# A change to a kernel

A Trainium2 kernel in Tile. Each change is traced through the code before it is run; then its result is given, and at the end why.

## The inputs

From the reference program:

~~~python
D_MODEL = 1024
BATCH = 1
SEQ = 512
DEPTH = 1
DEC_BATCH = 1
DEC_SEQ = 1024
PAST_LEN = 128
D_FF = 2816
MIX_WIDTH = D_MODEL
RG_WIDTH = D_MODEL // 4
RG_HEADS = 4
RG_BW = RG_WIDTH // RG_HEADS
RG_C = 8.0
CONV_W = 4
CONV_LEFT = 2
ATT_HEADS = 4
HEAD_DIM = D_MODEL // 16
ATT_WIDTH = ATT_HEADS * 2 * HEAD_DIM
F_WIDTH = MIX_WIDTH - RG_WIDTH - ATT_WIDTH
F_GROUPS = 4
F_GW = F_WIDTH // F_GROUPS
Q_BLOCK = 128
SPLITS = [RG_WIDTH, 2 * RG_WIDTH, 2 * RG_WIDTH + ATT_WIDTH, 2 * RG_WIDTH + 2 * ATT_WIDTH, 2 * RG_WIDTH + 3 * ATT_WIDTH]
V_OFF = 2 * RG_WIDTH + 2 * ATT_WIDTH
IN_WIDTH = 2 * RG_WIDTH + 3 * ATT_WIDTH + F_WIDTH
ALPHA = (2.0 * DEPTH) ** 0.25
BETA = (8.0 * DEPTH) ** -0.25
LN_EPS = 1e-5
NORM_EPS = 1e-5
kernel_name = 'hymba_rglru_diffattn_fnet_macaron_encoder'
~~~

The reference program's inputs, by name, type and shape:

~~~text
x_prompt: float32 [1, 512, 1024]
x_sample: float32 [1, 1024, 1024]
ln_g: float32 [1, 3, 1024]
ln_b: float32 [1, 3, 1024]
ffn1_wg: float32 [1, 1024, 2816]
ffn1_wu: float32 [1, 1024, 2816]
ffn1_wd: float32 [1, 2816, 1024]
ffn2_wg: float32 [1, 1024, 2816]
ffn2_wu: float32 [1, 1024, 2816]
ffn2_wd: float32 [1, 2816, 1024]
w_in: float32 [1, 1024, 2304]
conv_w: float32 [1, 4, 256]
conv_b: float32 [1, 256]
rg_wa: float32 [1, 2, 4, 64, 64]
rg_ba: float32 [1, 2, 256]
rg_wx: float32 [1, 2, 4, 64, 64]
rg_bx: float32 [1, 2, 256]
rg_lambda: float32 [1, 2, 256]
lambda_qk: float32 [1, 4, 64]
subln_g: float32 [1, 128]
w_out: float32 [1, 1024, 1024]
~~~

## The kernel

This version passes the check below.

~~~python
import math
from contextlib import ExitStack
import numpy as np
import concourse.bacc as bacc
import concourse.bass as bass
import concourse.tile as tile
from concourse import mybir
from concourse.bass_utils import run_bass_kernel_spmd
from concourse.masks import make_identity
dt = mybir.dt
F32, F32R, F16 = dt.float32, dt.float32r, dt.float16
AF = mybir.ActivationFunctionType
ALU = mybir.AluOpType
PSUM = bass.MemoryType.PSUM
DRAM = bass.MemoryType.DRAM
P = 128
D = 1024
KD = D // P
FF = 2816
CH = 512
SEQS = (512, 1024)
RG, HEADS, HD = 256, 4, 64
ATT = HEADS * 2 * HD
FW, FGW = 256, 64
ALPHA = 2.0 ** 0.25
EPS = 1e-5
LAM_INIT = 0.8 - 0.6 * math.exp(0.0)
OFF_Q, OFF_K, OFF_V, OFF_F = 2 * RG, 2 * RG + ATT, 2 * RG + 2 * ATT, 2 * RG + 3 * ATT
PASSES = ((0, 0), (0, 1), (1, 0))
DIST0 = 896
NCH, TPC = 3, CH // P
CHUNKS = ((0, 0), (1, 0), (1, CH))
SLOTS = {"xt": 3, "w": 5, "a": 14, "r": 2, "b": 3}
BANKS = {"mm": 4, "big": 2}
SQ_SCALE = 2.0 ** 64
def f32(ap):
    return ap.bitcast(F32)
class Kernel:
    def __init__(self, tc, ins, outs):
        self.tc, self.nc, self.ins, self.outs = tc, tc.nc, ins, outs
    def slot(self, tag, shape, dtype=F32):
        return self.pool.tile([P] + shape, dtype, tag=tag, name=tag, bufs=SLOTS[tag])
    def psum(self, tag, shape):
        return self.ps.tile([P] + shape, F32, tag=tag, name=tag, bufs=BANKS[tag])
    def tiny(self, tag, shape):
        return self.small.tile([P] + shape, F32, tag=tag, name=tag)
    def split(self, hi, lo, src):
        self.nc.scalar.copy(hi, src)
        self.nc.vector.tensor_sub(lo, src, f32(hi))
    def mm3(self, out, lhs, rhs, first, last):
        for n, (l, r) in enumerate(PASSES):
            self.nc.tensor.matmul(out, lhs(l), rhs(r), start=first and n == 0, stop=last and n == 2)
    def weights(self, src):
        _, a, b = src.shape
        raw = self.slot("r", [a, b])
        self.nc.sync.dma_start(raw, src)
        w = self.slot("w", [2, a, b], F32R)
        self.split(w[:, 0], w[:, 1], raw)
        return w
    def transposed(self, xt, col, x):
        ps = self.psum("big", [KD, P])
        for k in range(KD):
            self.nc.tensor.transpose(ps[:, k, :], x[:, k * P:(k + 1) * P], self.ident)
        self.split(xt[:, 0, :, col:col + P], xt[:, 1, :, col:col + P], ps)
    def load_rows(self, src, c):
        xs = []
        for t in range(TPC):
            x = self.slot("a", [D])
            self.nc.sync.dma_start(x, src[t * P:(t + 1) * P, :])
            xs.append(x)
        return xs
    def to_columns(self, rows):
        xt = self.slot("xt", [2, KD, CH], F32R)
        for t, x in enumerate(rows):
            self.transposed(xt, t * P, x)
        return xt
    def ln_params(self, i):
        p = self.slot("w", [2, D])
        for j, n in enumerate(("ln_g", "ln_b")):
            self.nc.sync.dma_start(p[:, j, :], self.ins[n][0][i:i + 1, :].to_broadcast([P, D]))
        return p
    def layer_norm(self, a, params, dst):
        nc = self.nc
        st = self.tiny("st", [2, 6])
        for i in range(2):
            nc.vector.bn_stats(st[:, i, :], a[:, i * CH:(i + 1) * CH])
        mv = self.tiny("mv", [2])
        nc.vector.bn_aggr(mv, st)
        rs = self.tiny("rs", [3])
        nc.vector.tensor_scalar_add(rs[:, 1:2], mv[:, 1:2], EPS / ALPHA ** 2)
        nc.gpsimd.tensor_tensor(rs[:, 0:1], rs[:, 1:2], self.mhalf[:, 0:1], op=ALU.pow)
        nc.vector.tensor_scalar(rs[:, 2:3], mv[:, 0:1], -1.0, rs[:, 0:1], op0=ALU.mult, op1=ALU.mult)
        nc.scalar.activation(a, a, AF.Identity, scale=rs[:, 0:1], bias=rs[:, 2:3])
        nc.vector.tensor_mul(a, a, params[:, 0, :])
        nc.gpsimd.tensor_add(a, a, params[:, 1, :])
        if dst is not None:
            nc.sync.dma_start(dst, a)
    def ffn(self, n, xts, accs, which, dsts, then):
        nc = self.nc
        wg, wu, wd = (self.ins[f"ffn{n}_{w}"][0] for w in ("wg", "wu", "wd"))
        def up(c, ws):
            pg, pu = self.psum("mm", [CH]), self.psum("mm", [CH])
            for pp, w in zip((pg, pu), ws):
                for k in range(KD):
                    self.mm3(pp, lambda l: w[:, l, k, :], lambda r: xts[c][:, r, k, :], k == 0, k == KD - 1)
            h = self.slot("b", [CH])
            nc.scalar.activation(h, pg, AF.Silu)
            nc.vector.tensor_mul(h, h, pu)
            ht = self.slot("a", [2, CH], F32R)
            self.split(ht[:, 0], ht[:, 1], h)
            return ht
        def down(c, ht, w):
            for t in range(TPC):
                pd = self.psum("big", [D])
                for dh in range(2):
                    sl = slice(dh * CH, (dh + 1) * CH)
                    self.mm3(pd[:, sl], lambda l: ht[:, l, t * P:(t + 1) * P], lambda r: w[:, r, 0, sl], True, True)
                nc.vector.scalar_tensor_tensor(accs[c][t], pd, 0.5 / ALPHA, accs[c][t], op0=ALU.mult, op1=ALU.add)
        C = len(dsts)
        for f0 in range(0, FF, P):
            ws = [self.weights(w[:, f0:f0 + P].rearrange("(k p) f -> p k f", p=P)) for w in (wg, wu)]
            w = self.weights(wd[f0:f0 + P, None, :])
            if f0 < FF - P:
                pending = None
                for c in range(C):
                    if callable(xts[c]):
                        xts[c] = xts[c]()
                    ht = up(c, ws)
                    if pending:
                        down(*pending, w)
                    pending = c, ht
                down(*pending, w)
            else:
                params = self.ln_params(which)
                for c in range(C):
                    down(c, up(c, ws), w)
                    for t in range(TPC):
                        self.layer_norm(accs[c][t], params, dsts[c][t * P:(t + 1) * P, :])
                    then(c)
    def project(self, xts):
        nc = self.nc
        w_in = self.ins["w_in"][0]
        def block(off):
            w = self.weights(w_in[:, off:off + P].rearrange("(k p) f -> p k f", p=P))
            for c in range(NCH):
                ps = self.psum("mm", [CH])
                for k in range(KD):
                    self.mm3(ps, lambda l: w[:, l, k, :], lambda r: xts[c][:, r, k, :], k == 0, k == KD - 1)
                q, c0 = CHUNKS[c]
                yield q, slice(c0, c0 + CH), ps
        def plain(name, off):
            for j in range(2):
                for q, sl, ps in block(off + j * P):
                    e = self.slot("b", [CH])
                    nc.scalar.copy(e, ps)
                    nc.sync.dma_start(self.scr[name, q][j, :, sl], e)
        plain("rx", 0)
        plain("rg", RG)
        for h in range(HEADS):
            sc = HD ** -0.5 * 2.0 ** (2 * (h + 1))
            for j, off in enumerate((OFF_Q, OFF_K)):
                for q, sl, ps in block(off + h * P):
                    e = [self.slot("b", [CH], F32R) for _ in range(2)]
                    if j == 0:
                        nc.scalar.mul(e[0], ps, sc)
                        nc.vector.scalar_tensor_tensor(e[1], ps, sc, f32(e[0]), op0=ALU.mult, op1=ALU.subtract)
                    else:
                        self.split(e[0], e[1], ps)
                    for l in range(2):
                        nc.sync.dma_start(f32(self.scr["qk", q, h, j])[l, :, sl], f32(e[l]))
        for j in range(2):
            off = OFF_V + j * 2 * P
            ws = [self.weights(w_in[i * CH:(i + 1) * CH, off:off + 2 * P].rearrange("(k p) f -> p k f", p=P)) for i in range(2)]
            for c in range(NCH):
                q, c0 = CHUNKS[c]
                for t in range(TPC):
                    ps = self.psum("mm", [CH])[:, :2 * P]
                    for k in range(KD):
                        self.mm3(ps, lambda l: xts[c][:, l, k, t * P:(t + 1) * P], lambda r: ws[k // 4][:, r, k % 4, :],
                                 k == 0, k == KD - 1)
                    e = self.slot("b", [2, 2 * P], F32R)
                    self.split(e[:, 0], e[:, 1], ps)
                    nc.sync.dma_start(f32(self.scr["v", q])[c0 // P + t, :, :, j * 2 * P:(j + 1) * 2 * P], f32(e))
        plain("f", OFF_F)
    def rglru_consts(self):
        nc, ins, c = self.nc, self.ins, self.consts
        self.cw = c.tile([P, 4, 2], F32, name="cw")
        self.cb = c.tile([P, 2], F32, name="cb")
        self.ba = c.tile([P, 2, 2, 2], F32, name="ba")
        v = c.tile([P, 6, 4], F32, name="softplus")
        lam = v[:, 5].rearrange("p (a b) -> p a b", a=2)
        for cb in range(2):
            s = slice(cb * P, (cb + 1) * P)
            nc.sync.dma_start(self.cw[:, :, cb], ins["conv_w"][0][:, s].rearrange("j p -> p j"))
            nc.sync.dma_start(self.cb[:, cb:cb + 1], ins["conv_b"][0][s, None])
            for g, n in enumerate(("rg_ba", "rg_bx")):
                nc.sync.dma_start(self.ba[:, :, g, cb], ins[n][0][:, s].rearrange("d p -> p d"))
            nc.sync.dma_start(lam[:, :, cb], ins["rg_lambda"][0][:, s].rearrange("d p -> p d"))
        l4, z, e, s2, poly = v[:, 5], v[:, 0], v[:, 1], v[:, 2], v[:, 3]
        nc.vector.tensor_scalar(z, l4, -1.0, None, op0=ALU.mult)
        nc.vector.tensor_tensor(e, z, l4, op=ALU.min)
        nc.scalar.activation(e, e, AF.Exp)
        nc.vector.tensor_scalar_add(s2, e, 2.0)
        nc.vector.reciprocal(s2, s2)
        nc.vector.tensor_mul(e, e, s2)
        nc.vector.tensor_mul(s2, e, e)
        nc.vector.memset(poly, 1.0 / 17)
        for k in range(15, 0, -2):
            nc.vector.tensor_mul(poly, poly, s2)
            nc.vector.tensor_scalar_add(poly, poly, 1.0 / k)
        nc.vector.tensor_mul(poly, poly, e)
        nc.vector.tensor_scalar(z, z, 0.0, None, op0=ALU.max)
        nc.vector.scalar_tensor_tensor(z, poly, 2.0, z, op0=ALU.mult, op1=ALU.add)
        self.cl = c.tile([P, 2, 2, 2], F32, name="cl")
        for j in range(2):
            nc.vector.tensor_scalar(self.cl[:, j].rearrange("p a b -> p (a b)"), z, (-8.0, 8.0)[j], None, op0=ALU.mult)
    def rglru_gates(self):
        nc = self.nc
        gw = [self.slot("a", [2, 2, 2, P], F32R) for _ in range(2)]
        raw = self.slot("r", [2, 2, 2, P])
        nc.vector.memset(raw, 0.0)
        for g, n in enumerate(("rg_wa", "rg_wx")):
            for hf in range(2):
                for d in range(2):
                    s = slice(hf * HD, (hf + 1) * HD)
                    nc.sync.dma_start(raw[s, d, g, :, s], self.ins[n][0][d, hf::2].rearrange("c i j -> i c j"))
        self.split(gw[0], gw[1], raw)
        return gw
    def rglru(self, q, S, gw):
        nc = self.nc
        nch = S // CH
        for cb in range(2):
            rx = self.slot("a", [S])
            nc.sync.dma_start(rx, self.scr["rx", q][cb])
            xc = self.slot("a", [S])
            nc.vector.tensor_scalar(xc, rx, self.cw[:, 2, cb:cb + 1], self.cb[:, cb:cb + 1], op0=ALU.mult, op1=ALU.add)
            for j, o in ((0, -2), (1, -1), (3, 1)):
                d, s = slice(max(0, -o), S - max(0, o)), slice(max(0, o), S + min(0, o))
                nc.vector.scalar_tensor_tensor(xc[:, d], rx[:, s], self.cw[:, j, cb:cb + 1], xc[:, d], op0=ALU.mult, op1=ALU.add)
            xs = []
            for c in range(nch):
                x = self.slot("a", [2, CH], F32R)
                self.split(x[:, 0], x[:, 1], xc[:, c * CH:(c + 1) * CH])
                xs.append(x)
            hs = []
            for d in range(2):
                gates = []
                for g in range(2):
                    o = self.slot("a", [S])
                    for c in range(nch):
                        ps = self.psum("mm", [CH])
                        self.mm3(ps, lambda l: gw[l][:, d, g, cb, :], lambda r: xs[c][:, r], True, True)
                        nc.scalar.activation(o[:, c * CH:(c + 1) * CH], ps, AF.Sigmoid, bias=self.ba[:, d, g, cb:cb + 1])
                    gates.append(o)
                r, i = gates
                a, m = self.slot("a", [S]), self.slot("a", [S])
                nc.scalar.activation(a, r, AF.Exp, scale=self.cl[:, 0, d, cb:cb + 1])
                nc.scalar.activation(r, r, AF.Tanh, scale=self.cl[:, 1, d, cb:cb + 1])
                nc.vector.tensor_mul(m, a, a)
                nc.vector.scalar_tensor_tensor(m, m, 1.0, r, op0=ALU.add, op1=ALU.mult)
                nc.scalar.activation(m, m, AF.Sqrt, scale=SQ_SCALE)
                nc.vector.scalar_tensor_tensor(i, i, SQ_SCALE ** -0.5, xc, op0=ALU.mult, op1=ALU.mult)
                nc.vector.tensor_mul(i, i, m)
                if d == 0:
                    nc.vector.tensor_tensor_scan(m, a, i, 0.0, op0=ALU.mult, op1=ALU.add)
                else:
                    nc.vector.tensor_tensor_scan(m[:, ::-1], a[:, ::-1], i[:, ::-1], 0.0, op0=ALU.mult, op1=ALU.add)
                hs.append(m)
            nc.vector.tensor_add(hs[0], hs[0], hs[1])
            g = self.slot("a", [S])
            nc.sync.dma_start(g, self.scr["rg", q][cb])
            nc.scalar.activation(g, g, AF.Gelu_apprx_tanh)
            nc.vector.tensor_mul(g, g, hs[0])
            for c in range(nch):
                sl = slice(c * CH, (c + 1) * CH)
                y = self.slot("a", [2, CH], F32R)
                self.split(y[:, 0], y[:, 1], g[:, sl])
                nc.sync.dma_start(f32(self.scr["y", q, cb])[:, :, sl].rearrange("a p s -> p a s"), f32(y))
    def attention_consts(self):
        nc, c = self.nc, self.consts
        lq = self.slot("b", [4, HD])
        nc.sync.dma_start(lq.rearrange("p a b -> p (a b)"),
                          self.ins["lambda_qk"][0].rearrange("a b -> (a b)")[None, :].to_broadcast([P, 4 * HD]))
        nc.vector.tensor_mul(lq[:, 0::2, :], lq[:, 0::2, :], lq[:, 1::2, :])
        self.lam = c.tile([P, 4], F32, name="lam")
        sm, self.nlam, self.subg = self.lam[:, 0:2], self.lam[:, 2:3], self.lam[:, 3:4]
        nc.vector.tensor_reduce(sm, lq[:, 0::2, :], axis=mybir.AxisListType.X, op=ALU.add)
        nc.scalar.activation(sm, sm, AF.Exp)
        nc.vector.tensor_sub(self.nlam, sm[:, 1:2], sm[:, 0:1])
        nc.vector.tensor_scalar_add(self.nlam, self.nlam, -LAM_INIT)
        nc.sync.dma_start(self.subg, self.ins["subln_g"][0][:, None])
        nc.vector.tensor_scalar(self.subg, self.subg, 1.0 - LAM_INIT, None, op0=ALU.mult)
    def distances(self):
        nc = self.nc
        t, d = (self.slot("a", [DIST0 + SEQS[1]], F16) for _ in range(2))
        nc.gpsimd.iota(t, pattern=[[-1, DIST0 + SEQS[1]]], base=DIST0, channel_multiplier=1, allow_small_or_imprecise_dtypes=True)
        nc.vector.scalar_tensor_tensor(d, t, -1.0, t, op0=ALU.mult, op1=ALU.min)
        return d
    def attention(self, q, S, h, dist):
        nc = self.nc
        NB, JQ = S // P, CH // P
        slope = 2.0 ** (-2 * (h + 1))
        pack = self.slot("xt", [8, S], F32R)
        qs, kd, vv = pack[:, 0:2], pack[:, 2:6].rearrange("p (a c) s -> p a c s", a=2), pack[:, 6:8].rearrange("p a (b e) -> p a b e", e=P)
        for i in range(2):
            s = slice(i * HD, (i + 1) * HD)
            nc.sync.dma_start(f32(qs[s]), f32(self.scr["qk", q, h, 0])[i].rearrange("(c p) s -> p c s", p=HD))
            for hl in range(2):
                nc.sync.dma_start(f32(kd[s, hl]), f32(self.scr["qk", q, h, 1])[hl].rearrange("(c p) s -> p c s", p=HD))
        for hl in range(2):
            nc.sync.dma_start(f32(vv[:, hl]), f32(self.scr["v", q])[:, :, hl, h * P:(h + 1) * P].rearrange("t p e -> p t e"))
        for qc in range(S // CH):
            wt = self.slot("xt", [2, NB, CH], F32R)
            zz = self.tiny("zz", [JQ, 2])
            for j in range(JQ):
                qb = qc * JQ + j
                sb = [self.slot("a", [S]) for _ in range(2)]
                mx = self.tiny("mx", [6])
                for c in range(2):
                    ps = self.psum("big", [S])
                    for kc in range(S // CH):
                        sl = slice(kc * CH, (kc + 1) * CH)
                        for hl in range(2):
                            nc.tensor.matmul(ps[:, sl], qs[:, c, qb * P:(qb + 1) * P], kd[:, hl, c, sl],
                                             start=hl == 0, stop=hl == 1)
                    x0 = DIST0 - P * qb
                    nc.vector.tensor_tensor_reduce(sb[c], ps, dist[:, x0:x0 + S], op0=ALU.add, op1=ALU.max,
                                                   scale=1.0, scalar=-3.0e38, accum_out=mx[:, c:c + 1])
                    nc.vector.tensor_scalar(mx[:, 2 + c:3 + c], mx[:, c:c + 1], -slope, None, op0=ALU.mult)
                    nc.scalar.activation(sb[c], sb[c], AF.Exp, scale=slope, bias=mx[:, 2 + c:3 + c],
                                         accum_out=zz[:, j, c:c + 1])
                nc.vector.reciprocal(mx[:, 4:5], zz[:, j, 1:2])
                nc.vector.tensor_scalar(mx[:, 5:6], mx[:, 4:5], zz[:, j, 0:1], self.nlam, op0=ALU.mult, op1=ALU.mult)
                nc.vector.scalar_tensor_tensor(sb[0], sb[1], mx[:, 5:6], sb[0], op0=ALU.mult, op1=ALU.add)
                ps = self.psum("big", [NB, P])
                for kb in range(NB):
                    nc.tensor.transpose(ps[:, kb, :], sb[0][:, kb * P:(kb + 1) * P], self.ident)
                sl = slice(j * P, (j + 1) * P)
                self.split(wt[:, 0, :, sl], wt[:, 1, :, sl], ps)
            po = self.psum("mm", [CH])
            for kb in range(NB):
                self.mm3(po, lambda l: vv[:, l, kb, :], lambda r: wt[:, r, kb, :], kb == 0, kb == NB - 1)
            o = self.slot("b", [CH])
            nc.scalar.copy(o, po)
            sq = self.slot("r", [CH])
            nc.gpsimd.tensor_mul(sq, o, o)
            pn = self.psum("mm", [CH])
            for j in range(JQ):
                nc.tensor.matmul(pn[:, j:j + 1], sq[:, j * P:(j + 1) * P], self.ones, start=True, stop=True)
            ms = self.tiny("ms", [2, JQ])
            nc.vector.scalar_tensor_tensor(ms[:, 0], zz[:, :, 0], EPS, zz[:, :, 0], op0=ALU.mult, op1=ALU.mult)
            nc.vector.scalar_tensor_tensor(ms[:, 0], pn[:, 0:JQ], 1.0 / P, ms[:, 0], op0=ALU.mult, op1=ALU.add)
            nc.gpsimd.tensor_tensor(ms[:, 1], ms[:, 0], self.mhalf[:, 0:JQ], op=ALU.pow)
            pb = self.psum("mm", [CH])
            for j in range(JQ):
                nc.tensor.transpose(pb[:, j * P:(j + 1) * P], ms[:, 1, j:j + 1].to_broadcast([P, P]), self.ident)
            nc.vector.scalar_tensor_tensor(o, o, self.subg, pb, op0=ALU.mult, op1=ALU.mult)
            y = [self.slot("b", [CH], F32R) for _ in range(2)]
            self.split(y[0], y[1], o)
            for l in range(2):
                nc.sync.dma_start(f32(self.scr["y", q, 2 + h])[l, :, qc * CH:(qc + 1) * CH], f32(y[l]))
    def fnet(self, q, S):
        nc = self.nc
        H = S // 2
        NS = H // P
        ct = self.slot("r", [2, 2 * P], F32R)
        nc.gpsimd.dma_start(ct, self.ins["chan"][q].rearrange("a p n -> p a n"))
        abs_ = []
        for cb in range(2):
            f, fp = self.slot("a", [S]), self.slot("a", [2, H])
            nc.sync.dma_start(f, self.scr["f", q][cb])
            nc.vector.tensor_add(fp[:, 0], f[:, :H], f[:, H:])
            nc.vector.tensor_sub(fp[:, 1], f[:, :H], f[:, H:])
            fs = self.slot("w", [2, 2, H], F32R)
            self.split(fs[:, 0], fs[:, 1], fp)
            ab = [self.slot("w", [NS, 2, 2 * P], F32R) for _ in range(2)]
            for s in range(NS):
                ps = self.psum("mm", [2, 2 * P])
                for m in range(2):
                    self.mm3(ps[:, m, :], lambda l: fs[:, l, m, s * P:(s + 1) * P], lambda r: ct[:, r, :], True, True)
                self.split(ab[0][:, s], ab[1][:, s], ps)
            abs_.append(ab)
        ys = [[self.slot("a", [S], F32R) for _ in range(2)] for _ in range(2)]
        tab = self.ins[f"dft{q}"]
        for m in range(2):
            pss = [self.psum("mm", [CH]) for _ in range(2)]
            for cs in range(2):
                for s in range(NS):
                    t = [self.slot("b", [H], F32R) for _ in range(2)]
                    for l in range(2):
                        nc.gpsimd.dma_start(t[l], tab[m, cs, l, s * P:(s + 1) * P, :])
                    for cb in range(2):
                        self.mm3(pss[cb][:, :H], lambda l: abs_[cb][l][:, s, m, cs * P:(cs + 1) * P], lambda r: t[r],
                                 cs == 0 and s == 0, cs == 1 and s == NS - 1)
            for cb in range(2):
                self.split(ys[cb][0][:, m::2], ys[cb][1][:, m::2], pss[cb][:, :H])
        for cb in range(2):
            for l in range(2):
                nc.sync.dma_start(f32(self.scr["y", q, 6 + cb])[l], f32(ys[cb][l]))
    def out_proj(self, c, src, dst, params):
        nc = self.nc
        w_out = self.ins["w_out"][0]
        q, c0 = CHUNKS[c]
        yt = self.slot("xt", [2, KD, CH], F32R)
        for e in range(KD):
            nc.sync.dma_start(f32(yt[:, :, e, :]), f32(self.scr["y", q, e])[:, :, c0:c0 + CH].rearrange("a p s -> p a s"))
        accs = self.load_rows(src, c)
        for dq in range(4):
            sl = slice(dq * 2 * P, (dq + 1) * 2 * P)
            ws = [self.weights(w_out[i * CH:(i + 1) * CH, sl].rearrange("(k p) f -> p k f", p=P)) for i in range(2)]
            for t in range(TPC):
                ps = self.psum("mm", [CH])[:, :2 * P]
                for e in range(KD):
                    self.mm3(ps, lambda l: yt[:, l, e, t * P:(t + 1) * P], lambda r: ws[e // 4][:, r, e % 4, :], e == 0, e == KD - 1)
                nc.vector.scalar_tensor_tensor(accs[t][:, sl], ps, 1.0 / ALPHA, accs[t][:, sl], op0=ALU.mult, op1=ALU.add)
                if dq == 3:
                    self.layer_norm(accs[t], params, None)
        return accs
    def run(self):
        tc, nc, ins = self.tc, self.nc, self.ins
        with ExitStack() as ctx:
            self.consts = c = ctx.enter_context(tc.tile_pool(name="consts", bufs=1))
            self.small = ctx.enter_context(tc.tile_pool(name="small", bufs=4))
            dram = ctx.enter_context(tc.tile_pool(name="dram", bufs=1, space=DRAM))
            self.ps = ctx.enter_context(tc.tile_pool(name="ps", bufs=1, space=PSUM))
            self.pool = ctx.enter_context(tc.tile_pool(name="slots", bufs=1))
            self.ident = c.tile([P, P], F32, name="ident")
            make_identity(nc, self.ident)
            self.mhalf = c.tile([P, 4], F32, name="mhalf")
            nc.vector.memset(self.mhalf, -0.5)
            self.ones = c.tile([P, 1], F32, name="ones")
            nc.vector.memset(self.ones, 1.0)
            self.scr = {}
            for q, S in enumerate(SEQS):
                for n in ("rx", "rg", "f"):
                    self.scr[n, q] = dram.tile([2, P, S], F32, name=f"{n}_{q}")
                for h in range(HEADS):
                    for j in range(2):
                        self.scr["qk", q, h, j] = dram.tile([2, P, S], F32R, name=f"qk{q}{h}{j}")
                self.scr["v", q] = dram.tile([S // P, P, 2, ATT], F32R, name=f"v_{q}")
                for e in range(KD):
                    self.scr["y", q, e] = dram.tile([2, P, S], F32R, name=f"y{q}{e}")
            x1 = [dram.tile([CH, D], F32, name=f"x1_{i}") for i in range(NCH)]
            xs = [(ins["x_prompt"], ins["x_sample"])[q][0][c0:c0 + CH, :] for q, c0 in CHUNKS]
            outs = [self.outs[q][0][c0:c0 + CH, :] for q, c0 in CHUNKS]
            self.rglru_consts()
            accs = [self.load_rows(x, i) for i, x in enumerate(xs)]
            xts = [lambda r=r: self.to_columns(r) for r in accs]
            nxt = {}
            def then(i):
                nxt[i] = self.to_columns(accs[i])
            self.ffn(1, xts, accs, 0, x1, then)
            self.project([nxt[i] for i in range(NCH)])
            gw = self.rglru_gates()
            for q, S in enumerate(SEQS):
                self.rglru(q, S, gw)
            self.attention_consts()
            dist = self.distances()
            for h in range(HEADS):
                self.attention(0, SEQS[0], h, dist)
            for q, S in enumerate(SEQS):
                self.fnet(q, S)
            accs = []
            for h in range(HEADS):
                self.attention(1, SEQS[1], h, dist)
                if h == 1:
                    params = self.ln_params(1)
                    accs.append(self.out_proj(0, x1[0], None, params))
            for i in range(1, NCH):
                accs.append(self.out_proj(i, x1[i], None, params))
            xts = [lambda r=r: self.to_columns(r) for r in accs]
            self.ffn(2, xts, accs, 2, outs, lambda i: None)
def _r12(x):
    b = np.asarray(x, np.float32).view(np.uint32).astype(np.uint64)
    b = (b + 0x7FF + ((b >> 12) & 1)) & 0xFFFFF000
    return b.astype(np.uint32).view(np.float32)
def _hi_lo(x):
    hi = _r12(x.astype(np.float32))
    return np.stack([hi, _r12(x - hi)])
def _tables():
    out = {}
    chan = []
    for q, S in enumerate(SEQS):
        s = np.arange(S // 2)[:, None]
        t = []
        for m in range(2):
            ang = 2 * np.pi * ((s * (2 * np.arange(S // 2)[None, :] + m)) % S) / S
            t.append(np.stack([_hi_lo(np.cos(ang)), _hi_lo(-np.sin(ang))]))
        out[f"dft{q}"] = np.ascontiguousarray(np.stack(t).astype(np.float32))
        c = np.arange(FGW)
        ang = 2 * np.pi * ((c[:, None] * c[None, :]) % FGW) / FGW
        m = np.zeros((P, 2, 2, FGW))
        for g in range(2):
            for i, w in enumerate((np.cos(ang), np.sin(ang))):
                m[g * FGW:(g + 1) * FGW, i, g, :] = w / math.sqrt(S * FGW)
        chan.append(_hi_lo(m.reshape(P, 2 * P)))
    out["chan"] = np.ascontiguousarray(np.stack(chan).astype(np.float32))
    return out
def kernel(**inputs):
    nc = bacc.Bacc("TRN2", target_bir_lowering=False, num_devices=1)
    arrays, ins = {}, {}
    for name, a in {**inputs, **_tables()}.items():
        a = np.ascontiguousarray(a)
        arrays[f"in_{name}"] = a
        ins[name] = nc.dram_tensor(f"in_{name}", a.shape, dt.from_np(a.dtype), kind="ExternalInput").ap()
    outs = [nc.dram_tensor(f"out_{i}", (1, S, D), F32, kind="ExternalOutput").ap() for i, S in enumerate(SEQS)]
    with tile.TileContext(nc) as tc:
        Kernel(tc, ins, outs).run()
    r = run_bass_kernel_spmd(nc, [arrays], core_ids=[0])
    return tuple(r.results[0][f"out_{i}"] for i in range(2))
~~~

## The check

Each version is built for the chip and then run in the instruction-level simulator with its race detector on. The run must end, and the outputs must be finite and agree with the reference within bounds. A version can fail by a data race, a semaphore race, a deadlock, NaN or inf, wrong values, a read of memory that it has not written, or a refusal by the build. The simulator fills memory that was never written with NaN and refuses most reads of bytes that still belong to an earlier tile. Tile gives a tile its slot at its first write; tiles of one tag take their slots in the order in which the code first writes them, while other ready work may be reordered; a deadlock over slots is found when the kernel is built. The race detector takes semaphore waits and drains, with what follows from them, as order. Queue order serves between TensorE's matmuls and transposes, except in the row-tile case below; on another engine it does not order a compute instruction's write after an earlier compute instruction's read, whatever the distance. It also counts as data races, when nothing orders them, two engines on one PSUM bank and 32-partition quadrant, reads included; two matmuls from different row tiles of one tiling mode into one bank and quadrant; and two Pool instructions in which different Q7 cores both read or both write the same 16 partitions, the cores being counted from each operand's start partition. A wait on an engine's compute instruction covers its earlier compute instructions. Most reads of SBUF or PSUM bytes last written under another tensor's name are refused, padding included.

## Change 1, to the kernel above

~~~diff
--- before.py
+++ after.py
@@ -1,5 +1,6 @@
 import math
 from contextlib import ExitStack
+from itertools import chain
 import numpy as np
 import concourse.bacc as bacc
 import concourse.bass as bass
@@ -31,10 +32,19 @@
 NCH, TPC = 3, CH // P
 CHUNKS = ((0, 0), (1, 0), (1, CH))
 SLOTS = {"xt": 3, "w": 5, "a": 14, "r": 2, "b": 3}
-BANKS = {"mm": 4, "big": 2}
+BANKS = {"big": 3, "mm": 2}
 SQ_SCALE = 2.0 ** 64
 def f32(ap):
     return ap.bitcast(F32)
+def run(steps):
+    for _ in steps:
+        pass
+def along(steps, others, after, each):
+    for n, _ in enumerate(steps):
+        if n >= after:
+            for _ in range(each):
+                next(others, None)
+    run(others)
 class Kernel:
     def __init__(self, tc, ins, outs):
         self.tc, self.nc, self.ins, self.outs = tc, tc.nc, ins, outs
@@ -99,13 +109,13 @@
         nc = self.nc
         wg, wu, wd = (self.ins[f"ffn{n}_{w}"][0] for w in ("wg", "wu", "wd"))
         def up(c, ws):
-            pg, pu = self.psum("mm", [CH]), self.psum("mm", [CH])
-            for pp, w in zip((pg, pu), ws):
+            ps = self.psum("big", [2, CH])
+            for i, w in enumerate(ws):
                 for k in range(KD):
-                    self.mm3(pp, lambda l: w[:, l, k, :], lambda r: xts[c][:, r, k, :], k == 0, k == KD - 1)
+                    self.mm3(ps[:, i, :], lambda l: w[:, l, k, :], lambda r: xts[c][:, r, k, :], k == 0, k == KD - 1)
             h = self.slot("b", [CH])
-            nc.scalar.activation(h, pg, AF.Silu)
-            nc.vector.tensor_mul(h, h, pu)
+            nc.scalar.activation(h, ps[:, 0, :], AF.Silu)
+            nc.vector.tensor_mul(h, h, ps[:, 1, :])
             ht = self.slot("a", [2, CH], F32R)
             self.split(ht[:, 0], ht[:, 1], h)
             return ht
@@ -143,7 +153,7 @@
         def block(off):
             w = self.weights(w_in[:, off:off + P].rearrange("(k p) f -> p k f", p=P))
             for c in range(NCH):
-                ps = self.psum("mm", [CH])
+                ps = self.psum("big", [CH])
                 for k in range(KD):
                     self.mm3(ps, lambda l: w[:, l, k, :], lambda r: xts[c][:, r, k, :], k == 0, k == KD - 1)
                 q, c0 = CHUNKS[c]
@@ -154,8 +164,9 @@
                     e = self.slot("b", [CH])
                     nc.scalar.copy(e, ps)
                     nc.sync.dma_start(self.scr[name, q][j, :, sl], e)
-        plain("rx", 0)
-        plain("rg", RG)
+                    yield
+        yield from plain("rx", 0)
+        yield from plain("rg", RG)
         for h in range(HEADS):
             sc = HD ** -0.5 * 2.0 ** (2 * (h + 1))
             for j, off in enumerate((OFF_Q, OFF_K)):
@@ -168,20 +179,22 @@
                         self.split(e[0], e[1], ps)
                     for l in range(2):
                         nc.sync.dma_start(f32(self.scr["qk", q, h, j])[l, :, sl], f32(e[l]))
+                    yield
         for j in range(2):
             off = OFF_V + j * 2 * P
             ws = [self.weights(w_in[i * CH:(i + 1) * CH, off:off + 2 * P].rearrange("(k p) f -> p k f", p=P)) for i in range(2)]
             for c in range(NCH):
                 q, c0 = CHUNKS[c]
                 for t in range(TPC):
-                    ps = self.psum("mm", [CH])[:, :2 * P]
+                    ps = self.psum("big", [2 * P])
                     for k in range(KD):
                         self.mm3(ps, lambda l: xts[c][:, l, k, t * P:(t + 1) * P], lambda r: ws[k // 4][:, r, k % 4, :],
                                  k == 0, k == KD - 1)
                     e = self.slot("b", [2, 2 * P], F32R)
                     self.split(e[:, 0], e[:, 1], ps)
                     nc.sync.dma_start(f32(self.scr["v", q])[c0 // P + t, :, :, j * 2 * P:(j + 1) * 2 * P], f32(e))
-        plain("f", OFF_F)
+                yield
+        yield from plain("f", OFF_F)
     def rglru_consts(self):
         nc, ins, c = self.nc, self.ins, self.consts
         self.cw = c.tile([P, 4, 2], F32, name="cw")
@@ -242,6 +255,7 @@
                 x = self.slot("a", [2, CH], F32R)
                 self.split(x[:, 0], x[:, 1], xc[:, c * CH:(c + 1) * CH])
                 xs.append(x)
+            yield
             hs = []
             for d in range(2):
                 gates = []
@@ -252,6 +266,7 @@
                         self.mm3(ps, lambda l: gw[l][:, d, g, cb, :], lambda r: xs[c][:, r], True, True)
                         nc.scalar.activation(o[:, c * CH:(c + 1) * CH], ps, AF.Sigmoid, bias=self.ba[:, d, g, cb:cb + 1])
                     gates.append(o)
+                    yield
                 r, i = gates
                 a, m = self.slot("a", [S]), self.slot("a", [S])
                 nc.scalar.activation(a, r, AF.Exp, scale=self.cl[:, 0, d, cb:cb + 1])
@@ -266,6 +281,7 @@
                 else:
                     nc.vector.tensor_tensor_scan(m[:, ::-1], a[:, ::-1], i[:, ::-1], 0.0, op0=ALU.mult, op1=ALU.add)
                 hs.append(m)
+                yield
             nc.vector.tensor_add(hs[0], hs[0], hs[1])
             g = self.slot("a", [S])
             nc.sync.dma_start(g, self.scr["rg", q][cb])
@@ -276,6 +292,7 @@
                 y = self.slot("a", [2, CH], F32R)
                 self.split(y[:, 0], y[:, 1], g[:, sl])
                 nc.sync.dma_start(f32(self.scr["y", q, cb])[:, :, sl].rearrange("a p s -> p a s"), f32(y))
+            yield
     def attention_consts(self):
         nc, c = self.nc, self.consts
         lq = self.slot("b", [4, HD])
@@ -296,47 +313,69 @@
         nc.gpsimd.iota(t, pattern=[[-1, DIST0 + SEQS[1]]], base=DIST0, channel_multiplier=1, allow_small_or_imprecise_dtypes=True)
         nc.vector.scalar_tensor_tensor(d, t, -1.0, t, op0=ALU.mult, op1=ALU.min)
         return d
-    def attention(self, q, S, h, dist):
-        nc = self.nc
-        NB, JQ = S // P, CH // P
-        slope = 2.0 ** (-2 * (h + 1))
-        pack = self.slot("xt", [8, S], F32R)
-        qs, kd, vv = pack[:, 0:2], pack[:, 2:6].rearrange("p (a c) s -> p a c s", a=2), pack[:, 6:8].rearrange("p a (b e) -> p a b e", e=P)
-        for i in range(2):
-            s = slice(i * HD, (i + 1) * HD)
-            nc.sync.dma_start(f32(qs[s]), f32(self.scr["qk", q, h, 0])[i].rearrange("(c p) s -> p c s", p=HD))
+    def attention(self, blocks, dist):
+        nc = self.nc
+        JQ = CH // P
+        def load(q, h):
+            S = SEQS[q]
+            pack = self.slot("xt", [8, S], F32R)
+            qs, kd = pack[:, 0:2], pack[:, 2:6].rearrange("p (a c) s -> p a c s", a=2)
+            vv = pack[:, 6:8].rearrange("p a (b e) -> p a b e", e=P)
+            for i in range(2):
+                s = slice(i * HD, (i + 1) * HD)
+                nc.sync.dma_start(f32(qs[s]), f32(self.scr["qk", q, h, 0])[i].rearrange("(c p) s -> p c s", p=HD))
+                for hl in range(2):
+                    nc.sync.dma_start(f32(kd[s, hl]), f32(self.scr["qk", q, h, 1])[hl].rearrange("(c p) s -> p c s", p=HD))
             for hl in range(2):
-                nc.sync.dma_start(f32(kd[s, hl]), f32(self.scr["qk", q, h, 1])[hl].rearrange("(c p) s -> p c s", p=HD))
-        for hl in range(2):
-            nc.sync.dma_start(f32(vv[:, hl]), f32(self.scr["v", q])[:, :, hl, h * P:(h + 1) * P].rearrange("t p e -> p t e"))
-        for qc in range(S // CH):
-            wt = self.slot("xt", [2, NB, CH], F32R)
-            zz = self.tiny("zz", [JQ, 2])
-            for j in range(JQ):
-                qb = qc * JQ + j
-                sb = [self.slot("a", [S]) for _ in range(2)]
-                mx = self.tiny("mx", [6])
-                for c in range(2):
-                    ps = self.psum("big", [S])
-                    for kc in range(S // CH):
-                        sl = slice(kc * CH, (kc + 1) * CH)
-                        for hl in range(2):
-                            nc.tensor.matmul(ps[:, sl], qs[:, c, qb * P:(qb + 1) * P], kd[:, hl, c, sl],
-                                             start=hl == 0, stop=hl == 1)
-                    x0 = DIST0 - P * qb
-                    nc.vector.tensor_tensor_reduce(sb[c], ps, dist[:, x0:x0 + S], op0=ALU.add, op1=ALU.max,
-                                                   scale=1.0, scalar=-3.0e38, accum_out=mx[:, c:c + 1])
-                    nc.vector.tensor_scalar(mx[:, 2 + c:3 + c], mx[:, c:c + 1], -slope, None, op0=ALU.mult)
-                    nc.scalar.activation(sb[c], sb[c], AF.Exp, scale=slope, bias=mx[:, 2 + c:3 + c],
-                                         accum_out=zz[:, j, c:c + 1])
-                nc.vector.reciprocal(mx[:, 4:5], zz[:, j, 1:2])
-                nc.vector.tensor_scalar(mx[:, 5:6], mx[:, 4:5], zz[:, j, 0:1], self.nlam, op0=ALU.mult, op1=ALU.mult)
-                nc.vector.scalar_tensor_tensor(sb[0], sb[1], mx[:, 5:6], sb[0], op0=ALU.mult, op1=ALU.add)
-                ps = self.psum("big", [NB, P])
-                for kb in range(NB):
-                    nc.tensor.transpose(ps[:, kb, :], sb[0][:, kb * P:(kb + 1) * P], self.ident)
-                sl = slice(j * P, (j + 1) * P)
-                self.split(wt[:, 0, :, sl], wt[:, 1, :, sl], ps)
+                nc.sync.dma_start(f32(vv[:, hl]), f32(self.scr["v", q])[:, :, hl, h * P:(h + 1) * P].rearrange("t p e -> p t e"))
+            return qs, kd, vv
+        packs, chunks = {}, {}
+        def scores(q, h, qb):
+            S = SEQS[q]
+            slope = 2.0 ** (-2 * (h + 1))
+            if qb == 0:
+                packs[q, h] = load(q, h)
+            qs, kd, _ = packs[q, h]
+            j = qb % JQ
+            if j == 0:
+                zz = self.tiny("zz", [JQ, 2])
+                chunks[q, h, qb // JQ] = [zz, None]
+            zz = chunks[q, h, qb // JQ][0]
+            sb = [self.slot("a", [S]) for _ in range(2)]
+            mx = self.tiny("mx", [6])
+            for c in range(2):
+                ps = self.psum("big", [S])
+                for kc in range(S // CH):
+                    sl = slice(kc * CH, (kc + 1) * CH)
+                    for hl in range(2):
+                        nc.tensor.matmul(ps[:, sl], qs[:, c, qb * P:(qb + 1) * P], kd[:, hl, c, sl],
+                                         start=hl == 0, stop=hl == 1)
+                x0 = DIST0 - P * qb
+                nc.vector.tensor_tensor_reduce(sb[c], ps, dist[:, x0:x0 + S], op0=ALU.add, op1=ALU.max,
+                                               scale=1.0, scalar=-3.0e38, accum_out=mx[:, c:c + 1])
+                nc.vector.tensor_scalar(mx[:, 2 + c:3 + c], mx[:, c:c + 1], -slope, None, op0=ALU.mult)
+                nc.scalar.activation(sb[c], sb[c], AF.Exp, scale=slope, bias=mx[:, 2 + c:3 + c],
+                                     accum_out=zz[:, j, c:c + 1])
+            return sb, mx
+        def weigh(q, h, qb, sb, mx):
+            NB, j = SEQS[q] // P, qb % JQ
+            chunk = chunks[q, h, qb // JQ]
+            zz = chunk[0]
+            if j == 0:
+                chunk[1] = self.slot("xt", [2, NB, CH], F32R)
+            wt = chunk[1]
+            nc.vector.reciprocal(mx[:, 4:5], zz[:, j, 1:2])
+            nc.vector.tensor_scalar(mx[:, 5:6], mx[:, 4:5], zz[:, j, 0:1], self.nlam, op0=ALU.mult, op1=ALU.mult)
+            nc.vector.scalar_tensor_tensor(sb[0], sb[1], mx[:, 5:6], sb[0], op0=ALU.mult, op1=ALU.add)
+            ps = self.psum("big", [NB, P])
+            for kb in range(NB):
+                nc.tensor.transpose(ps[:, kb, :], sb[0][:, kb * P:(kb + 1) * P], self.ident)
+            sl = slice(j * P, (j + 1) * P)
+            self.split(wt[:, 0, :, sl], wt[:, 1, :, sl], ps)
+        def values(q, h, qc):
+            NB = SEQS[q] // P
+            zz, wt = chunks.pop((q, h, qc))
+            vv = packs[q, h][2]
             po = self.psum("mm", [CH])
             for kb in range(NB):
                 self.mm3(po, lambda l: vv[:, l, kb, :], lambda r: wt[:, r, kb, :], kb == 0, kb == NB - 1)
@@ -359,6 +398,20 @@
             self.split(y[0], y[1], o)
             for l in range(2):
                 nc.sync.dma_start(f32(self.scr["y", q, 2 + h])[l, :, qc * CH:(qc + 1) * CH], f32(y[l]))
+        ahead, whole = scores(*blocks[0]), None
+        for n, block in enumerate(blocks):
+            now = ahead
+            if n + 1 < len(blocks):
+                ahead = scores(*blocks[n + 1])
+            if whole:
+                values(*whole)
+                whole = None
+            weigh(*block, *now)
+            q, h, qb = block
+            if qb % JQ == JQ - 1:
+                whole = q, h, qb // JQ
+            yield
+        values(*whole)
     def fnet(self, q, S):
         nc = self.nc
         H = S // 2
@@ -379,6 +432,7 @@
                 for m in range(2):
                     self.mm3(ps[:, m, :], lambda l: fs[:, l, m, s * P:(s + 1) * P], lambda r: ct[:, r, :], True, True)
                 self.split(ab[0][:, s], ab[1][:, s], ps)
+                yield
             abs_.append(ab)
         ys = [[self.slot("a", [S], F32R) for _ in range(2)] for _ in range(2)]
         tab = self.ins[f"dft{q}"]
@@ -392,30 +446,31 @@
                     for cb in range(2):
                         self.mm3(pss[cb][:, :H], lambda l: abs_[cb][l][:, s, m, cs * P:(cs + 1) * P], lambda r: t[r],
                                  cs == 0 and s == 0, cs == 1 and s == NS - 1)
+                    yield
             for cb in range(2):
                 self.split(ys[cb][0][:, m::2], ys[cb][1][:, m::2], pss[cb][:, :H])
         for cb in range(2):
             for l in range(2):
                 nc.sync.dma_start(f32(self.scr["y", q, 6 + cb])[l], f32(ys[cb][l]))
-    def out_proj(self, c, src, dst, params):
+    def out_proj(self, c, src, params, accs):
         nc = self.nc
         w_out = self.ins["w_out"][0]
         q, c0 = CHUNKS[c]
         yt = self.slot("xt", [2, KD, CH], F32R)
         for e in range(KD):
             nc.sync.dma_start(f32(yt[:, :, e, :]), f32(self.scr["y", q, e])[:, :, c0:c0 + CH].rearrange("a p s -> p a s"))
-        accs = self.load_rows(src, c)
+        accs += self.load_rows(src, c)
         for dq in range(4):
             sl = slice(dq * 2 * P, (dq + 1) * 2 * P)
             ws = [self.weights(w_out[i * CH:(i + 1) * CH, sl].rearrange("(k p) f -> p k f", p=P)) for i in range(2)]
             for t in range(TPC):
-                ps = self.psum("mm", [CH])[:, :2 * P]
+                ps = self.psum("mm", [2 * P])
                 for e in range(KD):
                     self.mm3(ps, lambda l: yt[:, l, e, t * P:(t + 1) * P], lambda r: ws[e // 4][:, r, e % 4, :], e == 0, e == KD - 1)
                 nc.vector.scalar_tensor_tensor(accs[t][:, sl], ps, 1.0 / ALPHA, accs[t][:, sl], op0=ALU.mult, op1=ALU.add)
                 if dq == 3:
                     self.layer_norm(accs[t], params, None)
-        return accs
+                yield
     def run(self):
         tc, nc, ins = self.tc, self.nc, self.ins
         with ExitStack() as ctx:
@@ -450,24 +505,22 @@
             def then(i):
                 nxt[i] = self.to_columns(accs[i])
             self.ffn(1, xts, accs, 0, x1, then)
-            self.project([nxt[i] for i in range(NCH)])
             gw = self.rglru_gates()
-            for q, S in enumerate(SEQS):
-                self.rglru(q, S, gw)
+            recurrent = chain(*(self.rglru(q, S, gw) for q, S in enumerate(SEQS)))
+            along(self.project([nxt[i] for i in range(NCH)]), recurrent, 12, 1)
             self.attention_consts()
             dist = self.distances()
-            for h in range(HEADS):
-                self.attention(0, SEQS[0], h, dist)
-            for q, S in enumerate(SEQS):
-                self.fnet(q, S)
-            accs = []
-            for h in range(HEADS):
-                self.attention(1, SEQS[1], h, dist)
-                if h == 1:
-                    params = self.ln_params(1)
-                    accs.append(self.out_proj(0, x1[0], None, params))
+            blocks = [[(q, h, b) for h in range(HEADS) for b in range(S // P)] for q, S in enumerate(SEQS)]
+            accs = [[] for _ in range(NCH)]
+            def prompt_out():
+                yield from self.fnet(1, SEQS[1])
+                params.append(self.ln_params(1))
+                yield from self.out_proj(0, x1[0], params[0], accs[0])
+            params = []
+            along(self.attention(blocks[0], dist), self.fnet(0, SEQS[0]), 2, 1)
+            along(self.attention(blocks[1], dist), prompt_out(), 2, 2)
             for i in range(1, NCH):
-                accs.append(self.out_proj(i, x1[i], None, params))
+                run(self.out_proj(i, x1[i], params[0], accs[i]))
             xts = [lambda r=r: self.to_columns(r) for r in accs]
             self.ffn(2, xts, accs, 2, outs, lambda i: None)
 def _r12(x):
~~~

### Trace

**Step 1. Hunks in order.**
- Header: `chain` is imported; `BANKS` becomes `{"big": 3, "mm": 2}`; `run` and `along` interleave generators.
- `ffn.up`: one `big` tile `[2, CH]` replaces two `mm` tiles.
- `project`: `mm` becomes `big`; it is now a generator that yields after each chunk.
- `rglru`: yields are added; the tags are unchanged (`a`, `mm`).
- `attention`: takes a block list, with `scores` one block ahead of `weigh`, and `values` after the following `scores`. Tags `xt`, `a`, `big`, `mm`, `b`, `r`, and the tiny tiles.
- `fnet`: yields after each `s`, also inside the loop that holds `pss`.
- `out_proj`: generator, fills a passed list, `mm` tile `[2 * P]`.
- `run`: gates move ahead of the projection; `along` pairs projection with rglru, and attention with fnet and `out_proj(0)`.

**Step 2. PSUM space.** The largest `big` tile is `[D]` or `[2, CH]`, 1024 fp32 = 4096 bytes = 2 banks; 3 × 2 = 6. `mm` has at most 512 fp32 = 1 bank; 2 × 1 = 2. The sum is 8 of 8 banks, so it fits. In `up`, `ps[:, i, :]` is exactly one bank, so the `start` of the second group clears bits in another bank than the first.

**Step 3. Does rglru read `rx` or `rg` before they are written?** `plain("rx", 0)` yields 2 × 3 = 6 times, n = 0..5, and `plain("rg", RG)` gives n = 6..11. `along(..., recurrent, 12, 1)` first advances rglru at n = 12, after the q block's first chunk. All twelve stores stand earlier in the code. The project generator yields 12 + 24 + 6 + 6 = 48 times, so 36 advances are available; rglru yields 8 per `cb`, 32 in all. `run(others)` would take any rest. No early read follows.

**Step 4. Slots during that pairing.** In code order, tag `a` at its worst holds `gw` 2, `xc` 1, `xs` 2, `r, i, a, m` 4, nine of 14. Rglru holds one `mm` tile at a time, never across a yield. Project holds its three `xt` tiles, and rglru takes none. `big` in project is evacuated before each yield. This part progresses.

**Step 5. Attention alone: can the lookahead starve `xt` (3 slots)?** At iteration 3 of prompt blocks, `scores(0,1,0)` loads pack 1 while pack 0 and `wt` of head 0 live: three. At iteration 4, `values(0,0,0)` precedes `weigh`, freeing pack 0 and the old `wt` before `chunk[1] = self.slot("xt", ...)`. Alone, it closes at exactly three.

**Step 6. Attention with fnet(0): who holds `mm`?** In `fnet`, `pss = [self.psum("mm", [CH]) for _ in range(2)]` takes both `mm` slots at its first matmuls and frees them only at `self.split(ys[cb][0][:, m::2], ..., pss[cb][:, :H])`, after all cs, s trips. The yield inside that loop now lets attention code in. The question is whether `values`, which needs `po = self.psum("mm", [CH])`, lands in that window.

For q = 0: H = 256, NS = 2. The first loop yields 2 × 2 = 4 times. Each `m` then has 2 × 2 = 4 yields. `along(self.attention(blocks[0], dist), self.fnet(0, SEQS[0]), 2, 1)` advances once for each n ≥ 2:

- n = 2, 3, 4, 5: yields 1 to 4, the channel stage.
- n = 6: yield 5, m = 0, cs = 0, s = 0; both `pss` are first written here.
- n = 7: yield 6, m = 0, cs = 0, s = 1.
- n = 8, 9 would give cs = 1, s = 0 and s = 1; the split follows at n = 10.

In attention, `whole` is set when `qb % JQ == JQ - 1`: blocks 3, 7, 11, 15. Block 7 is (0, 1, 3), so at iteration 8 `values(0, 1, 0)` runs before yield 8. That is between yields 6 and 7 of fnet, with both `mm` slots held and two of the four accumulation steps unwritten.

**Step 7. Could the scheduler simply run the remaining fnet matmuls first?** Other ready work may be reordered, so a blocked `po` alone need not stop them. Their right operand, however, is `t = [self.slot("b", [H], F32R) for _ in range(2)]`, filled by `nc.gpsimd.dma_start(t[l], ...)`. Inside `values`, `o = self.slot("b", [CH])` is first written by `nc.scalar.copy(o, po)`, and `y` takes two more `b` tiles. These come earlier in code than the `t` of cs = 1, s = 0.

Tiles of one tag are first written in code order. The cycle is therefore:
- `t` for cs = 1, s = 0 must come after `o` is first written;
- `o` needs `po`;
- `po` needs an `mm` slot, held by `pss`;
- `pss` is released only after the matmuls with cs = 1, which need that `t`.

Nothing outside the ring can release a slot: `BANKS["mm"]` is 2 and both are in `pss`. This does not depend on timing.

**Step 8. Is the same found in the sample pairing?** For fnet(1), NS = 4, with 8 yields in the channel stage and two advances per block. Yields 9, 10 come at n = 6 and 11, 12 at n = 7, with m = 0 ending at yield 16. `values` at iteration 8 falls inside again, the same ring.

A second ring appears there: `out_proj` takes `yt` from `xt` at yield 25, n = 14. At iteration 15, `scores` of the next head needs a pack, while the present pack, `wt` and `yt` fill three slots. `wt` is freed only after `weigh(15)`, whose `big` tile comes after that `scores`. `yt` needs later `mm` tiles behind the `po` of iteration 16. That blocks as well.

**Step 9. Other risks, briefly.** `w` in fnet: `fs` + 2 `ab` per `cb`, six requests against five, but the first `fs` is free by then. `params` is appended before `params[0]` is read, since `along` drains `others`. The `y` stores of q = 0 precede `out_proj(0)` in code. The new operands use engines and memories the rules allow: matmuls write PSUM, and VectorE takes one PSUM tensor input in `nc.vector.tensor_mul(h, h, ps[:, 1, :])`.

**Step 10. Weighing.** The `mm`/`b` ring of step 7 is certain on every schedule and met in the first attention pairing, while the kernel is being built. The rings of step 8 stand behind it. No race or value fault found would come earlier. The forecast is a deadlock over slots.

Verdict before the run: it deadlocks (chance of passing: 4 in 100).

### Result

The version deadlocked.

~~~text
DeadlockException: Deadlock detected!
Tile mm_9442 (needed by I-9443, InstMatmult from kernel.py::62) is waiting for a slot of tag 'mm' (without tag= or offset=, a tile's tag is its name) of pool 'ps' (bufs=2); all of that tag's slots are held by mm_9370, mm_9371.
Tile xt_9480 (needed by I-9489, InstTensorCopy from kernel.py::58) is waiting for a slot of tag 'xt' (without tag= or offset=, a tile's tag is its name) of pool 'slots' (bufs=3); all of that tag's slots are held by xt_9180, xt_9277, xt_9382.
If the tiles on a line above must be live at the same time, raise bufs= for their tag or give some of them another tag.
  line 560, in kernel: with tile.TileContext(nc) as tc:
~~~

## Trying a fix

Steps 6 and 7 found it: mm_9370 and mm_9371 are `pss`, mm_9442 is `po`, and xt_9480 waits behind `values`. The accumulators need another tag. Step 8's `xt` ring stands behind it, so `yt` must live between two head changes.

~~~diff
--- before.py
+++ after.py
@@ -438,5 +438,5 @@
         tab = self.ins[f"dft{q}"]
         for m in range(2):
-            pss = [self.psum("mm", [CH]) for _ in range(2)]
+            pss = self.psum("big", [2, CH])
             for cs in range(2):
                 for s in range(NS):
@@ -445,9 +445,9 @@
                         nc.gpsimd.dma_start(t[l], tab[m, cs, l, s * P:(s + 1) * P, :])
                     for cb in range(2):
-                        self.mm3(pss[cb][:, :H], lambda l: abs_[cb][l][:, s, m, cs * P:(cs + 1) * P], lambda r: t[r],
+                        self.mm3(pss[:, cb, :H], lambda l: abs_[cb][l][:, s, m, cs * P:(cs + 1) * P], lambda r: t[r],
                                  cs == 0 and s == 0, cs == 1 and s == NS - 1)
                     yield
             for cb in range(2):
-                self.split(ys[cb][0][:, m::2], ys[cb][1][:, m::2], pss[cb][:, :H])
+                self.split(ys[cb][0][:, m::2], ys[cb][1][:, m::2], pss[:, cb, :H])
         for cb in range(2):
             for l in range(2):
@@ -519,5 +519,5 @@
             params = []
             along(self.attention(blocks[0], dist), self.fnet(0, SEQS[0]), 2, 1)
-            along(self.attention(blocks[1], dist), prompt_out(), 2, 2)
+            along(self.attention(blocks[1], dist), prompt_out(), 1, 3)
             for i in range(1, NCH):
                 run(self.out_proj(i, x1[i], params[0], accs[i]))
~~~

One `big` tile holds both sums, a bank each, leaving two for attention and both `mm` slots for `values`. Three advances from n = 1 put fnet's 24 yields at n = 1 to 8 and `out_proj`'s 16 at n = 9 to 14, before the pack of n = 15. In code order `xt` peaks at three, `w` at five, `a` at nine. PSUM and SBUF totals stay unchanged. The remaining risk is a miscounted lifetime or a race not yet reached; a pass is likely. Chance of passing: 88 in 100.

The patched version passed the check.

The run confirms that the patched version builds and passes, though it was not run on a chip. The patch cures the fault: `pss` leaves both `mm` slots free, and every `yield` stays. It gives up one `big` tile while `pss` lives, and the pace `2, 2`. No run tested the `1, 3` line alone. For "must live between two head changes": `yt` could also be loaded after the pairing, with `out_proj(0)` run there.

## Why change 1 failed

The check gives the rule: tiles of one tag are first written in code order. A tile held across a `yield` therefore closes a ring when the code let in waits for that tile's slot while the tile's remaining work waits behind that code. Before the change `fnet` ran whole, no attention code fell inside it, and `mm` had four slots.

On a chip. The build stops while the instructions are being ordered, so no program exists and nothing reaches a chip.

The trace in hindsight. Steps 6 and 7 decided it and hold: the recount puts the first write of `pss` at n = 6, `po` at iteration 8 and the split at n = 10. The message shows both `mm` slots held; the `b` link rests on the code and is not named there.

Step 8's second ring, `yt` against the next pack, follows from the code, but no run showed it, since the build stopped earlier. The patched version changes the pace as well, so its pass does not test that ring apart. At `1, 3`, `yt` is loaded at n = 9 and last read at n = 14, before the pack of n = 15.

To carry over. When a generator is interleaved with other code, list the slots still held at each `yield`. Look for both halves of a ring, directly or through further tiles: code let in there that can go on only when a held slot is released, and remaining work of the held tile that waits behind that code, as through a tag whose tiles are first written in code order. Either half alone is safe: in the patched version the `t` tiles still come behind `o` in tag `b`, but `po` no longer waits for `pss`.
